# A change to a kernel

A Trainium2 kernel in Tile for eight cores. Each change is traced through the code before it is run; then its result is given, and at the end why.

## The inputs

From the reference program:

~~~python
D_MODEL = 1024
BATCH = 1
SEQ = 2048
DEPTH = 1
D_CONV = 512
CONV_K = 3
N_HEADS = 8
HEAD_DIM = 64
D_ATTN = N_HEADS * HEAD_DIM
N_IDX_HEADS = 8
IDX_DIM = 64
TOPK_MAX = 256
Q_BLOCK = 128
N_BUCKETS = 32
MAX_EXACT = 16
MAX_DISTANCE = 128
D_FF = -(-8 * D_MODEL // (3 * 256)) * 256
EPS = 1e-6
PROJ_SIZES = (
    D_CONV, D_CONV, D_CONV,
    D_ATTN, HEAD_DIM, HEAD_DIM,
    N_IDX_HEADS * IDX_DIM, IDX_DIM,
    N_IDX_HEADS,
    D_MODEL, D_MODEL,
)
N_PROJ = int(sum(PROJ_SIZES))
PROJ_SPLITS = [int(v) for v in np.cumsum(PROJ_SIZES)[:-1]]
kernel_name = "hybrid_shortconv_dsa_gated_block"
_drawn_inputs = setup_float32
def setup_float32(seed: int = 0) -> dict:
    key = jax.random.key(0)
    ks = jax.random.split(key, 16)
    f32 = jnp.float32
    nrm = lambda k, shape, scale: jax.random.normal(k, shape, f32) * scale
    return {
        "x": nrm(ks[0], (BATCH, SEQ, D_MODEL), 1.0),
        "g_mix": 1.0 + nrm(ks[1], (DEPTH, D_MODEL), 0.02),
        "w_in": nrm(ks[2], (DEPTH, D_MODEL, N_PROJ), D_MODEL ** -0.5),
        "b_gate": nrm(ks[3], (DEPTH, 2 * D_MODEL), 0.02),
        "conv_w": nrm(ks[4], (DEPTH, CONV_K, D_CONV), CONV_K ** -0.5),
        "w_branch_a": nrm(ks[5], (DEPTH, D_CONV, D_MODEL), D_CONV ** -0.5),
        "w_branch_b": nrm(ks[6], (DEPTH, D_ATTN, D_MODEL), D_ATTN ** -0.5),
        "w_out": nrm(ks[7], (DEPTH, D_MODEL, D_MODEL), D_MODEL ** -0.5),
        "rel_bias": nrm(ks[8], (N_BUCKETS, N_HEADS), 0.5),
        "g_ffn": 1.0 + nrm(ks[9], (DEPTH, D_MODEL), 0.02),
        "w_ffn_gate": nrm(ks[10], (DEPTH, D_MODEL, D_FF), D_MODEL ** -0.5),
        "w_ffn_up": nrm(ks[11], (DEPTH, D_MODEL, D_FF), D_MODEL ** -0.5),
        "w_ffn_down": nrm(ks[12], (DEPTH, D_FF, D_MODEL), D_FF ** -0.5),
        "g_final": 1.0 + nrm(ks[13], (D_MODEL,), 0.02),
    }
def setup_float32(seed=0):
    import zlib
    import numpy as np
    out = dict(_drawn_inputs(seed))
    spreads = {}
    factors = {'b_gate': 8.0, 'rel_bias': 3.096, 'g_ffn': 4.255, 'g_final': 2.743}
    for name, (base, spread) in spreads.items():
        noise = np.random.default_rng([zlib.crc32(name.encode()), seed]).standard_normal(out[name].shape)
        drawn = base * np.exp(spread * noise) if base else spread * noise
        out[name] = __import__('jax').numpy.asarray(drawn.astype(out[name].dtype))
    for name, factor in factors.items():
        out[name] = (out[name] * factor).astype(out[name].dtype)
    return out
def setup_inputs():
    return {k: jnp.asarray(v).astype(jnp.bfloat16) for k, v in setup_float32(0).items()}
~~~

## The kernel

This version passes the check below.

~~~python
import math
from contextlib import ExitStack
import numpy as np
import ml_dtypes
import concourse.bass as bass
from concourse import mybir
from concourse.libnrt import PhysicalAddress, get_dma_mask_from_physical, logical_to_physical_core_id
BF = mybir.dt.bfloat16
F32 = mybir.dt.float32
F16 = mybir.dt.float16
ALU = mybir.AluOpType
AF = mybir.ActivationFunctionType
AX = mybir.AxisListType
S, D, H, DFF, TOPK = 2048, 1024, 8, 2816, 256
NFB = DFF // 128
EPS = 1e-6
BIG = 1e30
N_ITER = 10
SAFE = 60.0
GROUPS = [list(range(8))]
def input_shard_spec():
    return {}
def _bucket(n):
    n = np.maximum(n, 0)
    with np.errstate(divide="ignore"):
        large = 16 + (
            np.log(np.maximum(n, 1).astype(np.float32) / np.float32(16))
            / np.float32(math.log(8.0))
            * np.float32(16)
        ).astype(np.int32)
    return np.where(n < 16, n, np.minimum(large, 31))
def _tables():
    u = np.arange(-124, 260)
    oh = np.zeros((4, 32, u.size), np.float32)
    for i in range(4):
        bk = _bucket(i + 128 - u)
        oh[i] = bk[None, :] == np.arange(32)[:, None]
    oh = oh.reshape(128, u.size)
    oh = np.concatenate([oh[:, 112 - 16 * c : 380 - 16 * c] for c in range(8)]).astype(ml_dtypes.bfloat16)
    c, sl, b, i = np.meshgrid(np.arange(8), np.arange(2), np.arange(8), np.arange(16), indexing="ij")
    t = (1024 * sl + 128 * b + 16 * c + i).reshape(-1)
    n = (t + 1).astype(np.float64)
    big = n > TOPK
    k = np.where(big, TOPK, 1)
    tok = np.zeros((S, 8), np.float32)
    ncols = np.where(t < 1024, 1024.0, 2048.0)
    tok[:, 0] = ncols / n
    tok[:, 1] = np.sqrt((k - 1) / (n - k + 1)) * 1.001 + 1e-3
    tok[:, 2] = np.sqrt((n - k) / k) * 1.001 + 1e-3
    tok[:, 3] = np.where(big, 3e38, -1e20)
    tok[:, 4] = np.where(big, 1e-30, 1e6)
    tok[:, 5] = (t >= 2).astype(np.float32)
    tok[:, 6] = t % 1024
    r = np.arange(128)
    ct = np.zeros((128, 272), np.float32)
    ct[:, 0:128] = np.eye(128)
    ct[:, 128:144] = r[:, None] % 16 == np.arange(16)
    ct[:, 144:272] = r[:, None] == r // 16
    return oh, tok, ct.astype(ml_dtypes.bfloat16)
def _to_rank0(tc, cc, arm, dst, src, sems, store):
    def phys(r):
        return logical_to_physical_core_id(arm.logical - arm.logical % 8 + r, arm.node_id_4 & 1, trn_type="TRN2")
    me = arm.logical % 8
    assert phys(me) == arm.pa.phys
    masks = [get_dma_mask_from_physical(phys(r), phys(0)) for r in range(8)]
    to = PhysicalAddress.from_phys(phys(0))
    if me == 0:
        cc.wait_entry_barrier(synchronizes=[dst])
        store(0, src)
        for r in (1, 2, 4, 5, 6, 7, 3):
            cc.wait_inc(sems[r - 1], masks[r].bit_count(), acquire=[dst[:, r]])
            store(r, dst[:, r])
        return
    cc.remote_dma(dst[:, me], src, remote_sem=sems[me - 1], pid=to.pnc, routing_id=to.rid, dma_engine_mask=masks[me])
def kernel(tc, ins, outs):
    nc = tc.nc
    V, A, G, PE, SP = nc.vector, nc.scalar, nc.gpsimd, nc.tensor, nc.sync
    out = outs[0]
    x = ins["x"][0]
    w_in = ins["w_in"][0].rearrange("(c p) n -> p c n", p=128)
    wa_d = ins["w_branch_a"][0].rearrange("(c p) n -> p c n", p=128)
    wb_d = ins["w_branch_b"][0].rearrange("(c p) n -> p c n", p=128)
    wo_d = ins["w_out"][0].rearrange("(c p) n -> p c n", p=128)
    wg_d = ins["w_ffn_gate"][0].rearrange("(c p) n -> p c n", p=128)
    wu_d = ins["w_ffn_up"][0].rearrange("(c p) n -> p c n", p=128)
    wd_d = ins["w_ffn_down"][0].rearrange("(c p) n -> p c n", p=128)
    oh_np, tok_np, ct_np = _tables()
    tok_d = nc.inline_tensor(tok_np, name="tok_tab")
    oh_d = nc.inline_tensor(oh_np, name="oh_tab")
    id_d = nc.inline_tensor(ct_np, name="id_tab")
    pid = nc.partition_id()
    ET = mybir.EngineType
    with ExitStack() as st:
        const = st.enter_context(tc.sbuf_pool(name="const", bufs=1))
        wp = st.enter_context(tc.sbuf_pool(name="wp", bufs=7))
        big = st.enter_context(tc.psum_pool(name="big", bufs=2))
        acc = st.enter_context(tc.psum_pool(name="acc", bufs=4))
        att_cm = tc.sbuf_pool(name="att", bufs=1)
        att = att_cm.__enter__()
        order = tc.manual_schedule(engines={ET.PE, ET.Activation, ET.DVE})
        order.__enter__()
        def cst(shape, dt, name, **kw):
            return const.tile(shape, dt, name=name, **kw)
        def at(shape, dt, name, **kw):
            return att.tile(shape, dt, name=name, **kw)
        def small(name, n=1):
            return const.tile([128, n], F32, name=name)
        def pacc(shape=(128, 512), dt=F32):
            return acc.tile(list(shape), dt, name="acc", tag="acc")
        def pbig():
            return big.tile([128, 1024], F32, name="big", tag="big")
        def wload(src, c, n, after=None, late=False):
            if late:
                t = ffp.tile([128, c, n], BF, name="wf", tag="wf", bufs=4)
            else:
                t = wp.tile([128, c, n], BF, name="w", tag="w")
            d = SP.dma_start(out=t[:], in_=src)
            if after is not None:
                tc.add_manual_dep(d.ins, after.ins.name, mybir.DependencyInfo(mybir.DependencyClass.Sync, mybir.DependencyReason.DATA), reason="send first")
            return t
        xs = [cst([128, D], BF, f"x{s}") for s in range(2)]
        xh = at([32, D], BF, "xh", tag="T7")
        gmix = cst([128, D], BF, "gmix", tag="gmix")
        gffn = cst([128, D], BF, "gffn")
        tok = [cst([128, 8], F32, f"tok{s}") for s in range(2)]
        ones = cst([128, 128], BF, "ones")
        ones1 = ones[0:1, :]
        relb = cst([128, 32, 8], BF, "relb")
        ctab = cst([128, 272], BF, "ctab")
        ident, own16, headrow = ctab[:, 0:128], ctab[:, 128:144], ctab[0:8, 144:272]
        oh = at([128, 268], BF, "oh")
        rel4 = cst([128, 8], BF, "rel4")
        r31 = cst([128, 8], BF, "r31")
        prow = cst([28, 128], BF, "prow")
        mhalf, phalf, iota8, hflag = small("mhalf"), small("phalf"), small("iota8", 8), small("hflag")
        w_kvi = at([128, 8, 712], BF, "w_kvi", tag="T6")
        xb = x.rearrange("(b t) d -> b t d", t=128)
        for s in range(2):
            SP.dma_start(out=xs[s][:], in_=xb[8 * s : 8 * s + 8, bass.ds(pid * 16, 16), :])
        SP.dma_start(out=gmix[:], in_=ins["g_mix"][0].partition_broadcast(128))
        tiny = small("tiny")
        V.memset(tiny[:], 1.0)
        A.activation(tiny[:], tiny[:], AF.Square)
        A.dma_start(out=ctab[:], in_=id_d[:, :])
        A.dma_start(out=xh[0:2, :], in_=x[bass.ds((pid * 16 + 2046) % 2048, 2), :])
        A.dma_start(out=xh[2:32, :], in_=xb[bass.ds((pid * 16 + 126) // 128, 15), bass.ds((pid * 16 + 126) % 128, 2), :])
        for lo, hi in ((0, 128), (640, 712), (128, 640)):
            SP.dma_start(out=w_kvi[:, :, lo:hi], in_=w_in[:, :, 2048 + lo : 2048 + hi])
        w_q = wload(w_in[:, :, 1536:2048], 8, 512)
        for i in range(4):
            SP.dma_start(out=rel4[32 * i : 32 * i + 32, :], in_=ins["rel_bias"][:, :])
        SP.dma_start(out=relb[:].rearrange("p b h -> p (b h)"), in_=ins["rel_bias"][:, :].flatten().partition_broadcast(128))
        SP.dma_start(out=r31[:], in_=ins["rel_bias"][31, :].partition_broadcast(128))
        SP.dma_start(out=prow[0:12, :], in_=ins["conv_w"][0].rearrange("k (c p) -> (k c) p", p=128))
        SP.dma_start(out=prow[12:28, :], in_=ins["b_gate"][0].rearrange("(c p) -> c p", p=128))
        SP.dma_start(out=oh[:], in_=oh_d[bass.ds(pid * 128, 128), :])
        SP.dma_start(out=hflag[:], in_=tok_d[bass.ds(pid * 256, 1), 5].partition_broadcast(128))
        for s in (1, 0):
            SP.dma_start(out=tok[s][:], in_=tok_d[bass.ds(pid * 256 + 128 * s, 128), :])
        warm = cst([128, 512], BF, "warm", tag="on")
        V.memset(warm[:], 0.0)
        for _ in range(23):
            ps = pacc()
            PE.matmul(ps[:], warm[:, 0:128], warm[:], start=True, stop=True)
        V.memset(mhalf[:], -0.5)
        V.memset(phalf[:], 0.5)
        V.memset(ones[:], 1.0)
        G.iota(iota8[:], pattern=[[1, 8]], base=0, channel_multiplier=0, allow_small_or_imprecise_dtypes=True)
        vw = at([128, 16, 65], BF, "vw")
        V.memset(vw[:, :, 64:65], 1.0)
        iota = at([128, 1024], F16, "iota", tag="T5")
        G.iota(iota[:], pattern=[[1, 1024]], base=0, channel_multiplier=0, allow_small_or_imprecise_dtypes=True)
        past, tri = at([128, 1024], BF, "past"), at([128, 1024], BF, "tri")
        def rms(src, gb, dst, p, tag, sq="A", halves=1):
            ss, rs = small(f"ss{tag}"), small(f"rs{tag}")
            if sq == "A":
                A.activation(dst, src, AF.Square, accum_out=ss[:p, :])
            else:
                V.scalar_tensor_tensor(dst, src, 1.0, src, ALU.mult, ALU.mult, accum_out=ss[:p, :])
            V.tensor_scalar(ss[:p, :], ss[:p, :], 1.0 / D, EPS, ALU.mult, ALU.add)
            G.tensor_tensor(rs[:p, :], ss[:p, :], mhalf[:p, :], ALU.pow)
            def scale(k):
                n = D // halves
                sl = slice(n * k, n * k + n)
                V.scalar_tensor_tensor(dst[:, sl], src[:, sl], rs[:p, :], gb[:p, sl], ALU.mult, ALU.mult)
            return scale
        hs = [cst([128, D], BF, f"h{s}") for s in range(2)]
        hh = at([32, D], BF, "hh", tag="T8")
        hT = cst([128, 8, 288], BF, "hT")
        hTg = hT[:].rearrange("p c (g t) -> p c g t", t=18)
        def transposed(src, dst, copies):
            for k in range(2):
                tp = pacc([128, 4, 128], BF)
                for c in range(4):
                    PE.transpose(tp[:, c, :], src[:, 512 * k + 128 * c : 512 * k + 128 * c + 128], ident)
                copies[k](dst[:, 4 * k : 4 * k + 4], tp[:].rearrange("p c (g t) -> p c g t", t=16) if len(dst.shape) == 4 else tp[:])
        sc0 = rms(xs[0][:], gmix, hs[0][:], 128, "m0", halves=2)
        sc1 = rms(xs[1][:], gmix, hs[1][:], 128, "m1", halves=2)
        sc0(0), sc0(1), sc1(0), sc1(1)
        sch = rms(xh[:], gmix, hh[:], 32, "mh")
        transposed(hs[0], hTg[:, :, 0:8, 2:18], (A.copy, A.copy))
        transposed(hs[1], hTg[:, :, 8:16, 2:18], (A.copy, V.tensor_copy))
        def mm_cols(ps, wt, lo, n, halo=False):
            if not halo:
                ps = ps.rearrange("n (g t) -> n g t", t=16)
            for c in range(8):
                PE.matmul(ps, wt[:, c, lo : lo + n], hT[:, c, :] if halo else hTg[:, c, :, 2:18], start=c == 0, stop=c == 7)
        mine = at([64, 3, 256], BF, "mine")
        every = at([64, 8, 3, 256], BF, "every", tag="T0")
        for i, lo in ((1, 640), (0, 0), (2, 64)):
            ps = pacc([64, 256])
            mm_cols(ps[:], w_kvi, lo, 64)
            last = (A.copy if i == 1 else V.tensor_copy)(mine[:, i, :], ps[:])
        sch(0)
        with tc.collective(replica_groups=GROUPS, shared_outs=[every[:]], sems=1) as cc:
            cc.remote_dma_broadcast_einops(
                every[:].rearrange("p r i t -> p r (i t)"), mine[:].rearrange("p i t -> p (i t)"),
                remote_sem=cc.sems[0], repeat="R p f -> S p R f")
            cc.wait_inc(cc.sems[0], 16, acquire=[every[:]])
        w_g = [wload(w_in[:, :, 2760 + 512 * i : 3272 + 512 * i], 8, 512, after=last if i == 0 else None) for i in range(2)]
        w_cx = wload(w_in[:, :, 1024:1536], 8, 512)
        w_cc = wload(w_in[:, :, 512:1024], 8, 512)
        w_cb = wload(w_in[:, :, 0:512], 8, 512)
        w_g += [wload(w_in[:, :, 2760 + 512 * i : 3272 + 512 * i], 8, 512) for i in range(2, 4)]
        SP.dma_start(out=gffn[:], in_=ins["g_ffn"][0].partition_broadcast(128))
        w_a = wload(wa_d, 4, 1024)
        w_b = wload(wb_d, 4, 1024)
        w_o = [wload(wo_d[:, :, 512 * i : 512 * i + 512], 8, 512) for i in range(2)]
        iqG = at([64, 16, 8, 16], BF, "iqG")
        qT = at([128, 4, 256], BF, "qT")
        rdiff = cst([128, 8], F32, "rdiff")
        rhi = cst([128, 8], BF, "rhi")
        V.tensor_tensor(rdiff[:], rel4[:], r31[:], ALU.subtract)
        V.tensor_copy(rhi[:], rdiff[:])
        bd = cst([128, 4, 8], BF, "bd")
        V.memset(bd[:], 0.0)
        for i in range(4):
            V.tensor_copy(bd[32 * i : 32 * i + 32, i, :], rhi[32 * i : 32 * i + 32, :])
        wsum = at([128, 2, 1152], BF, "wsum")
        G.memset(wsum[:], 0.0)
        iwT = at([8, 256], BF, "iwT")
        ps = pacc([8, 256])
        mm_cols(ps[:], w_kvi, 704, 8)
        V.tensor_copy(iwT[:], ps[:])
        for b in range(4):
            ps = pacc([128, 256])
            mm_cols(ps[:], w_kvi, 128 + 128 * b, 128)
            for par in range(2):
                (V.tensor_copy if par else A.copy)(iqG[:, :, 2 * b + par, :], ps[64 * par : 64 * par + 64, :].rearrange("p (g t) -> p g t", t=16))
        tp = pacc([128, 8, 32], BF)
        for c in range(8):
            PE.transpose(tp[:, c, :], hh[:, 128 * c : 128 * c + 128], ctab[0:32, 0:32])
        V.tensor_copy(hTg[:, :, :, 0:2], tp[:].rearrange("p c (g t) -> p c g t", t=2))
        ps = pacc([128, 2, 8, 16])
        PE.matmul(ps[:].rearrange("p s g t -> p (s g t)"), headrow, iwT[:], start=True, stop=True)
        for s in range(2):
            V.tensor_tensor(wsum[:, s].rearrange("p (g x) -> p g x", x=144)[:, :, 0:16], ps[:, s], own16[:, None, :].broadcast_to([128, 8, 16]), ALU.mult)
        for b in range(4):
            ps = pacc([128, 256])
            mm_cols(ps[:], w_q, 128 * b, 128)
            A.mul(qT[:, b, :], ps[:], 0.125)
        biasT = at([128, 2, 4, 32], BF, "biasT")
        def bias_unit():
            ps = pacc([128, 2, 4, 4, 8])
            for j in range(2):
                for g in range(4):
                    o = 128 * (1 - j) + 12 - 4 * g
                    PE.matmul(ps[:, j, g], oh[:, o : o + 128], bd[:].rearrange("p i h -> p (i h)"), start=j == 0 and g == 0, stop=True, skip_group_check=True)
            for par in range(2):
                for j in range(2):
                    V.tensor_copy(biasT[:, par, :, 16 * j : 16 * j + 16], ps[:, j].rearrange("p g i h -> p h (g i)")[:, par::2])
        pT = cst([128, 28], F32, "pT")
        pTh = cst([128, 16], F32, "pTh")
        yaT = cst([128, 4, 256], BF, "yaT")
        cv = {}
        def conv_part(b, k):
            halo = k < 2
            ps = pacc([128, 288 if halo else 256])
            mm_cols(ps[:], (w_cx, w_cc, w_cb)[k], 128 * b, 128, halo=halo)
            t = const.tile([128, 288], F32, name=f"cv{k}", tag=f"cv{k}", bufs=1 if k == 2 else 2)
            A.copy(t[:, : 288 if halo else 256], ps[:])
            cv[k] = t
            if k == 1:
                u = cv[0]
                uv = u[:].rearrange("p (g t) -> p g t", t=18)
                y = const.tile([128, 16, 16], F32, name="y", tag="y", bufs=1)
                cv["y"] = y
                G.tensor_tensor(u[:], u[:], t[:], ALU.mult)
                G.tensor_scalar(uv[:, 0, 0:2], uv[:, 0, 0:2], hflag[:], None, ALU.mult)
                G.tensor_scalar(y[:], uv[:, :, 0:16], pT[:, b : b + 1], None, ALU.mult)
                tv = t[:, 0:256].rearrange("p (g t) -> p g t", t=16)
                for d in (1, 2):
                    G.tensor_scalar(tv, uv[:, :, d : 16 + d], pT[:, 4 * d + b : 4 * d + b + 1], None, ALU.mult)
                    G.tensor_tensor(y[:], y[:], tv, ALU.add)
            if k == 2:
                G.tensor_tensor(yaT[:, b, :], t[:, 0:256], cv["y"][:].rearrange("p g t -> p (g t)"), ALU.mult)
        ev = every[:].rearrange("p r i (b t) -> p i b r t", t=16)
        wins = [at([128 - 64 * i, 2048], BF, f"win{i}") for i in range(2)]
        wv = at([64, 2048], BF, "wv", tag="T4")
        def spread(dst, lo, i, s, eng):
            o = dst[lo : lo + 64, 1024 * s : 1024 * s + 1024].rearrange("p (b r t) -> p b r t", r=8, t=16)
            eng(o, ev[:, i, 8 * s : 8 * s + 8])
        sqq = cst([128, 1024], BF, "sqq", tag="mt")
        sqk = cst([128, 2048], BF, "sqk", tag="xr0")
        bmax, nmax, lim, prod, flag = small("bmax"), small("nmax", 2), small("lim"), small("prod", 4), small("flag")
        nmb, okb = cst([128, 2], BF, "nmb"), cst([1, 1], BF, "okb")
        unsafe = cst([1, 1], mybir.dt.int32, "unsafe")
        def squares():
            G.tensor_tensor(sqq[:], qT[:].rearrange("p h t -> p (h t)"), qT[:].rearrange("p h t -> p (h t)"), ALU.mult)
            G.tensor_tensor(sqk[:], wins[0][:], wins[0][:], ALU.mult)
        def norms():
            ps = big.tile([128, 24], F32, name="big", tag="big")
            for c in range(24):
                src = sqq[:, 128 * c : 128 * c + 128] if c < 8 else sqk[:, 128 * c - 1024 : 128 * c - 896]
                PE.matmul(ps[:, c : c + 1], src, ones[:, 0:1], start=True, stop=True, skip_group_check=True)
            V.tensor_reduce(nmb[:, 0:1], ps[:, 0:8], AX.X, ALU.max)
            V.tensor_reduce(nmb[:, 1:2], ps[:, 8:24], AX.X, ALU.max)
        def bias_bound():
            bd2 = cst([128, 32, 8], F32, "bd2", tag="on")
            V.tensor_tensor(bd2[:], relb[:], r31[:, None, :].broadcast_to([128, 32, 8]), ALU.subtract)
            V.tensor_reduce(bmax[:], bd2[:].rearrange("p b h -> p (b h)"), AX.X, ALU.max, apply_absolute_value=True)
            V.tensor_scalar(lim[:], bmax[:], -1.0, SAFE, ALU.mult, ALU.add)
            V.tensor_scalar(lim[:], lim[:], 0.0, None, ALU.max)
            V.tensor_tensor(lim[:], lim[:], lim[:], ALU.mult)
        def safety():
            ps = big.tile([1, 2, 128], BF, name="big", tag="big")
            for k in range(2):
                PE.transpose(ps[:, k, :], nmb[:, k : k + 1], ident)
            yield
            V.tensor_reduce(prod[0:1, 0:2], ps[:], AX.X, ALU.max)
            V.scalar_tensor_tensor(prod[0:1, 2:3], prod[0:1, 0:1], 0.5, prod[0:1, 1:2], ALU.mult, ALU.mult)
            V.tensor_tensor(okb[:], prod[0:1, 2:3], lim[0:1, :], ALU.is_lt)
            yield
            pf = big.tile([128, 1], F32, name="big", tag="big")
            PE.matmul(pf[:], ones1, okb[:], start=True, stop=True)
            V.tensor_scalar(unsafe[:], okb[:], -1.0, 1.0, ALU.mult, ALU.add)
            yield
            V.tensor_copy(flag[:], pf[:])
            yield
        bias_bound()
        class Sl:
            pass
        sl = [Sl(), Sl()]
        for s in range(2):
            o = sl[s]
            o.W = 1024 * (s + 1)
            o.ng = o.W // 512
            o.raw = at([128, o.W], F32, f"raw{s}", tag=("T3", "T6")[s])
            o.st6 = at([128, o.ng, 6], F32, f"st6{s}")
            for n in ("mu", "e2", "sd", "lo", "wd", "sa", "sb", "y", "ny", "nz", "dd", "hi", "chi", "thr"):
                setattr(o, n, small(f"{n}{s}"))
            o.mv, o.v8 = small(f"mv{s}", 2), small(f"v8{s}", 8)
            o.cn, o.c2 = small(f"cn{s}", N_ITER), small(f"c2{s}", N_ITER)
        need = small("need")
        V.memset(need[:], sl[0].W - 2 * TOPK + 0.5)
        def scores(s, relu_dve, extra=None):
            o = sl[s]
            q = 2 * s
            items = [[(q, 7, 512, 0), (q, 6, 512, 512)], [(q, 5, 512, 0), (q, 4, 512, 512)],
                      [(q, 3, 512, 0), (q, 2, 384, 512), (q, 0, 128, 896)],
                      [(q, 1, 256, 0), (q + 1, 7, 512, 512), (q + 1, 5, 256, 256)],
                      [(q + 1, 6, 384, 0), (q + 1, 4, 128, 384)]]
            items += [[(q, g, 512, 0), (q, g - 1, 512, 512)] for q in range(2 * s) for g in (7, 5, 3, 1)]
            n = len(items)
            lasts = {}
            for i, it in enumerate(items):
                for k, (q, g, w, at_) in enumerate(it):
                    lasts[q] = (i, k)
            rts, scs = {}, {}
            def dots(i):
                d = pbig()
                w_ = 0
                for q, g, w, a in items[i]:
                    PE.matmul(d[:, a : a + w], iqG[:, 8 * s + g].rearrange("p h t -> p (h t)"),
                              wins[1][0:64, 512 * q : 512 * q + w], start=True, stop=True, skip_group_check=True)
                    w_ = max(w_, a + w)
                r = att.tile([128, 1024], BF, name="r", tag="r", bufs=6)
                if relu_dve(i):
                    V.tensor_scalar(r[:, 0:w_], d[:, 0:w_], 0.0, None, ALU.max)
                else:
                    A.activation(r[:, 0:w_], d[:, 0:w_], AF.Relu)
                rts[i] = r
            def sums(i):
                r = rts.pop(i)
                done = []
                for k, (q, g, w, a) in enumerate(items[i]):
                    new = q not in scs
                    if new:
                        scs[q] = pacc()
                    last = lasts[q] == (i, k)
                    PE.matmul(scs[q][:, 0:w], wsum[:, s, 128 * g : 128 * g + 128], r[:, a : a + w], start=new, stop=last, skip_group_check=True)
                    if last:
                        done.append(q)
                for q in done:
                    z = 512 * (q - 2 * s)
                    if z >= 0:
                        V.tensor_tensor(scs[q][:], scs[q][:], past[:, z : z + 512], ALU.mult)
                    V.bn_stats(o.st6[:, q, :], scs[q][:])
                ready.extend(done)
            def masked(g):
                sc = scs.pop(g)
                q = 512 * (g - o.ng + 2)
                if q >= 0:
                    PE.matmul(sc[:], ident, tri[:, q : q + 512], start=False, stop=True, skip_group_check=True)
                A.copy(o.raw[:, 512 * g : 512 * g + 512], sc[:])
            ready, held = [], []
            for i in range(0, n, 2):
                dots(i)
                if i + 1 < n:
                    dots(i + 1)
                if i >= 2:
                    sums(i - 2), sums(i - 1)
                for g in held:
                    masked(g)
                held, ready[:] = list(ready), []
                if extra and i in extra:
                    extra[i]()
            for i in range((n - 1) // 2 * 2, n):
                sums(i)
            for g in held:
                masked(g)
            V.bn_aggr(o.mv[:], o.st6[:].rearrange("p g s -> p (g s)"))
            def fin():
                for g in list(scs):
                    masked(g)
            return fin
        def bracket(s):
            o, tk = sl[s], tok[s]
            mv, mu, e2, sd = o.mv, o.mu, o.e2, o.sd
            V.tensor_scalar(mu[:], mv[:, 0:1], tk[:, 0:1], None, ALU.mult)
            V.scalar_tensor_tensor(e2[:], mv[:, 0:1], mv[:, 0:1], mv[:, 1:2], ALU.mult, ALU.add)
            V.tensor_scalar(e2[:], e2[:], tk[:, 0:1], None, ALU.mult)
            V.tensor_tensor(sd[:], mu[:], mu[:], ALU.mult)
            V.tensor_tensor(e2[:], e2[:], sd[:], ALU.subtract)
            V.tensor_scalar(e2[:], e2[:], 0.0, None, ALU.max)
            with tc.high_priority():
                G.tensor_tensor(sd[:], e2[:], phalf[:], ALU.pow)
            V.tensor_scalar(o.wd[:], tk[:, 1:2], tk[:, 2:3], None, ALU.add)
            def rest():
                V.tensor_scalar(o.lo[:], sd[:], tk[:, 1:2], -1.0, ALU.mult, ALU.mult)
                V.tensor_tensor(o.lo[:], o.lo[:], mu[:], ALU.add)
                V.tensor_scalar(o.wd[:], o.wd[:], sd[:], tk[:, 4:5], ALU.mult, ALU.add)
                V.reciprocal(o.sa[:], o.wd[:])
                V.tensor_scalar(o.sb[:], o.lo[:], o.sa[:], -1.0, ALU.mult, ALU.mult)
            return rest
        def normalized(s):
            o = sl[s]
            o.s16 = at([128, o.W], F16, f"s16{s}", tag=("TL2", "TL1")[s])
            o.j = at([128, o.W], F16, f"j16{s}", tag=("T5", "T0")[s])
            n = 1024
            A.activation(o.s16[:, 0:n], o.raw[:, 0:n], AF.Relu, bias=o.sb[:], scale=o.sa[:])
            if s:
                V.tensor_scalar(o.raw[:, n:], o.raw[:, n:], o.lo[:], 0.0, ALU.subtract, ALU.max)
                V.tensor_scalar(o.s16[:, n:], o.raw[:, n:], o.sa[:], None, ALU.mult)
            V.memset(o.y[:], 0.5)
        def clamped(s, k):
            o = sl[s]
            h = slice(k * o.W // 2, (k + 1) * o.W // 2)
            if s and k:
                A.mul(o.raw[:, h], o.raw[:, h], o.sa[:])
            else:
                A.activation(o.raw[:, h], o.raw[:, h], AF.Relu if s else AF.Identity, bias=o.sb[:], scale=o.sa[:])
        def search(s, *its):
            o = sl[s]
            for i in its:
                V.tensor_scalar(o.j[:], o.s16[:], o.y[:], 0.0, ALU.is_ge, ALU.add, accum_out=o.cn[:, i : i + 1])
                V.tensor_scalar(o.dd[:], o.cn[:, i : i + 1], float(TOPK), 0.5, ALU.is_ge, ALU.subtract)
                V.scalar_tensor_tensor(o.y[:], o.dd[:], 2.0 ** -(i + 1), o.y[:], ALU.mult, ALU.add)
        def search0(*its):
            o = sl[0]
            for i in its:
                if i == 0:
                    V.memset(o.ny[:], -0.5)
                y, z = ((o.ny, o.nz), (o.nz, o.ny))[i % 2]
                A.activation(o.j[:], o.s16[:], AF.Sign, bias=y[:], accum_out=o.cn[:, i : i + 1])
                A.activation(o.dd[:], o.cn[:, i : i + 1], AF.Sign, bias=need[:])
                A.activation(z[:], o.dd[:], AF.Identity, bias=y[:], scale=-(2.0 ** -(i + 2)))
        def to_dve(n):
            o = sl[0]
            V.tensor_scalar(o.y[:], (o.ny, o.nz)[n % 2][:], -1.0, None, ALU.mult)
            V.tensor_scalar(o.cn[:, 0:n], o.cn[:, 0:n], 0.5, float(o.W // 2), ALU.mult, ALU.add)
        def finish_top(s):
            o = sl[s]
            V.tensor_scalar(o.hi[:], o.y[:], 2.0 ** -(N_ITER + 1), None, ALU.add)
            V.scalar_tensor_tensor(o.c2[:], o.cn[:], float(TOPK), o.cn[:], ALU.is_lt, ALU.mult)
            vm = at([128, o.W], F32, f"vm{s}", tag=("T5", "T0")[s])
            V.scalar_tensor_tensor(vm[:], o.s16[:], o.hi[:], o.raw[:], ALU.is_lt, ALU.mult)
            yield
            V.tensor_reduce(o.chi[:], o.c2[:], AX.X, ALU.max)
            V.max(o.v8[:], vm[:])
            yield
            V.tensor_scalar(o.chi[:], o.chi[:], -1.0, float(TOPK - 1), ALU.mult, ALU.add)
            V.tensor_scalar(o.chi[:], o.chi[:], 7.0, None, ALU.min)
            V.scalar_tensor_tensor(o.v8[:], iota8[:], o.chi[:], o.v8[:], ALU.is_ge, ALU.mult)
            V.tensor_reduce(o.thr[:], o.v8[:], AX.X, ALU.max)
            V.tensor_tensor(o.thr[:], o.thr[:], tok[s][:, 3:4], ALU.min)
            o.sel = at([128, o.W], BF, f"sel{s}", tag=("T7", "TL0")[s])
            V.tensor_scalar(o.sel[:], o.raw[:], o.thr[:], None, ALU.is_ge)
            yield
        def flip_mask(s, q, eng):
            o = sl[s]
            if q == 0:
                o.mT = at([128, o.W // 128, 128], BF, f"mT{s}", tag=("T8", "T4")[s])
            ps = pacc([128, 8, 128], BF)
            for g in range(8):
                PE.transpose(ps[:, g, :], o.sel[:, 1024 * q + 128 * g : 1024 * q + 128 * g + 128], ident)
            eng(o.mT[:, 8 * q : 8 * q + 8, :], ps[:])
        gate = cst([128, 16, 256], BF, "gate")
        mg = cst([128, 8, 256], BF, "mg")
        def gate_unit(b):
            ps = pacc([128, 256])
            mm_cols(ps[:], w_g[b // 4], 128 * (b % 4), 128)
            A.activation(gate[:, b, :], ps[:], AF.Tanh, bias=pTh[:, b : b + 1], scale=0.5)
            if b % 4 == 3:
                G.tensor_scalar(gate[:, b - 3 : b + 1, :], gate[:, b - 3 : b + 1, :], 0.5, 0.5, ALU.mult, ALU.add)
        def a_unit(b):
            ps = pacc([128, 2, 256])
            for e in range(2):
                for c in range(4):
                    PE.matmul(ps[:, e, :], w_a[:, c, 128 * (b + e) : 128 * (b + e) + 128], yaT[:, c, :], start=c == 0, stop=c == 3)
            V.tensor_tensor(gate[:, b : b + 2, :], gate[:, b : b + 2, :], ps[:], ALU.mult)
        units = [lambda b=b: gate_unit(b) for b in range(6)]
        for b in range(4):
            units += [lambda b=b, k=k: conv_part(b, k) for k in range(3)]
            units += [lambda b=b: gate_unit(b) for b in (6 + 2 * b, 7 + 2 * b)]
        units += [lambda b=b: gate_unit(b) for b in (14, 15)] + [lambda b=b: a_unit(b) for b in range(0, 8, 2)]
        def fill(n, keep=0):
            for _ in range(min(n, len(units) - keep)):
                units.pop(0)()
        attnT = cst([128, 4, 256], BF, "attnT")
        def exact(s, on):
            W, nch = 1024 * (s + 1), 8 * (s + 1)
            sel = sl[s].sel
            L = at([128, W], F32, "xl", tag="T0")
            P = at([128, W], BF, "xp", tag="T5")
            off = at([128, W], F32, "xo", tag="T6")
            PT = at([128, 16, 128], BF, "xt", tag="T3")
            zb = at([128, 288], BF, "xz")
            m, den = small(f"xm{s}"), small(f"xd{s}")
            V.tensor_scalar(off[:], sel[:], 1.0, BIG, ALU.subtract, ALU.mult)
            for h in range(8):
                hp, par = divmod(h, 2)
                hs_ = slice(64 * par, 64 * par + 64)
                V.memset(zb[:], 0.0)
                V.tensor_copy(zb[:, 128:160], biasT[:, par, hp, :])
                for g in range(W // 512):
                    ps = pacc()
                    near = [c for c in range(4 * g, 4 * g + 4) if c - 8 * s >= -1]
                    PE.matmul(ps[:], qT[hs_, hp, 128 * s : 128 * s + 128], wins[0][hs_, 512 * g : 512 * g + 512], start=True, stop=not near, skip_group_check=True)
                    for c in near:
                        o, z = 128 * (c - 4 * g), 128 - 16 * (c - 8 * s)
                        PE.matmul(ps[:, o : o + 128], zb[:, z : z + 128], ident, start=False, stop=True, skip_group_check=True)
                    V.tensor_tensor(L[:, 512 * g : 512 * g + 512], ps[:], sel[:, 512 * g : 512 * g + 512], ALU.mult)
                V.tensor_tensor(L[:], L[:], off[:], ALU.add)
                V.tensor_reduce(m[:], L[:], AX.X, ALU.max)
                V.tensor_scalar(m[:], m[:], -1.0, None, ALU.mult)
                A.activation(P[:], L[:], AF.Exp, bias=m[:], accum_out=den[:])
                for q in range(nch // 8):
                    tp = pacc([128, 8, 128], BF)
                    for g in range(8):
                        PE.transpose(tp[:, g, :], P[:, 1024 * q + 128 * g : 1024 * q + 128 * g + 128], ident)
                    V.tensor_copy(PT[:, 8 * q : 8 * q + 8, :], tp[:])
                ps = pacc([128, 64])
                for c in range(nch):
                    PE.matmul(ps[:], PT[:, c, :], vw[:, c, 0:64], start=c == 0, stop=c == nch - 1)
                V.reciprocal(den[:], den[:])
                V.tensor_scalar(on[:, hp, par, :], ps[:], den[:], None, ALU.mult)
        def attend(s, extra=None):
            ob = sl[s]
            nch = 8 * (s + 1)
            o = [pacc([128, 4, 65]) for _ in range(2)]
            pms = {}
            def qk(c):
                j = c - 8 * s
                lo = 16 * max(j, 0)
                n = 128 - lo
                b0, b1 = (16 if j < 0 else 0), (16 if j == 7 else 32)
                L = pbig()
                Lv = L[:].rearrange("p (a x) -> p a x", a=2)[:, :, 0 : 4 * n].rearrange("p a (h t) -> p a h t", h=4)
                for par in range(2):
                    PE.matmul(Lv[:, par], wins[0][64 * par : 64 * par + 64, 128 * c : 128 * c + 128],
                              qT[64 * par : 64 * par + 64, :, 128 * s + lo : 128 * s + 128], start=True, stop=j < -1, skip_group_check=True)
                if j >= -1:
                    for par in range(2):
                        PE.matmul(Lv[:, par, :, 0 : b1 - b0], ident, biasT[:, par, :, b0:b1], start=False, stop=True, skip_group_check=True)
                p = att.tile([128, 8, 128], BF, name="p", tag="r", bufs=6)
                pm = att.tile([128, 8, 128], BF, name="pm", tag="r", bufs=6)
                if lo:
                    G.memset(pm[:, :, 0:lo], 0.0)
                A.activation(p[:, :, lo:].rearrange("p (a h) t -> p a h t", a=2), Lv, AF.Exp, scale=flag[:])
                V.tensor_tensor(pm[:, :, lo:], p[:, :, lo:], ob.mT[:, c, None, lo:].broadcast_to([128, 8, n]), ALU.mult)
                pms[c] = pm
            def pv(c):
                pm = pms.pop(c)
                for par in range(2):
                    for hp in range(4):
                        PE.matmul(o[par][:, hp, :], pm[:, 4 * par + hp, :], vw[:, c, :], start=c == 0 and hp == 0, stop=c == nch - 1, skip_group_check=True)
            for c in range(0, nch, 2):
                qk(c), qk(c + 1)
                if c:
                    pv(c - 2), pv(c - 1)
                if extra and c in extra:
                    extra[c]()
            pv(nch - 2), pv(nch - 1)
            rec = small(f"rec{s}", 8)
            on = att.tile([128, 4, 2, 64], BF, name=f"on{s}", tag=f"on{s}")
            for par in range(2):
                V.reciprocal(rec[:, 4 * par : 4 * par + 4], o[par][:, :, 64])
                V.tensor_tensor(on[:, :, par, :], o[par][:, :, 0:64], rec[:, 4 * par : 4 * par + 4, None].broadcast_to([128, 4, 64]), ALU.mult)
            def flip():
                ps = pacc([128, 4, 128], BF)
                for hp in range(4):
                    PE.transpose(ps[:, hp, :], on[:, hp].rearrange("p a d -> p (a d)"), ident)
                V.tensor_copy(attnT[:, :, 128 * s : 128 * s + 128], ps[:])
            return flip, on
        x1 = [cst([128, D], F32, f"x1{s}", tag=f"xr{s}") for s in range(2)]
        h2T = cst([128, 8, 2, 128], BF, "h2T")
        sf, x1g = [small(f"sf{s}", 2) for s in range(2)], {}
        def post_b(s, b):
            cs = slice(128 * s, 128 * s + 128)
            ps = pacc([128, 4, 128])
            for e in range(4):
                for c in range(4):
                    PE.matmul(ps[:, e, :], w_b[:, c, 128 * (b + e) : 128 * (b + e) + 128], attnT[:, c, cs], start=c == 0, stop=c == 3)
            t = const.tile([128, 4, 128], F32, name="mt", tag="mt", bufs=1)
            V.tensor_tensor(t[:], gate[:, 8 + b : 12 + b, cs], ps[:], ALU.mult)
            G.tensor_tensor(mg[:, b : b + 4, cs], t[:], gate[:, b : b + 4, cs], ALU.add)
        def post_o(s, n):
            cs = slice(128 * s, 128 * s + 128)
            ps = pacc()
            for c in range(8):
                PE.matmul(ps[:], mg[:, c, cs], w_o[n][:, c, :], start=c == 0, stop=c == 7)
            h = slice(512 * n, 512 * n + 512)
            V.tensor_tensor(x1[s][:, h], ps[:], xs[s][:, h], ALU.add)
            if n == 0:
                x1g[s] = at([128, D], F32, f"x1g{s}", tag=("T0", "T6")[s])
            A.activation(hs[s][:, h], x1[s][:, h], AF.Square, accum_out=sf[s][:, n : n + 1])
            (V if n else G).tensor_tensor(x1g[s][:, h], x1[s][:, h], gffn[:, h], ALU.mult)
        def post_n(s):
            V.tensor_tensor(sf[s][:, 0:1], sf[s][:, 0:1], sf[s][:, 1:2], ALU.add)
            V.tensor_scalar(sf[s][:, 0:1], sf[s][:, 0:1], 1.0 / D, EPS, ALU.mult, ALU.add)
            G.tensor_tensor(sf[s][:, 1:2], sf[s][:, 0:1], mhalf[:], ALU.pow)
            V.tensor_scalar(hs[s][:, 0:512], x1g[s][:, 0:512], sf[s][:, 1:2], None, ALU.mult)
            A.activation(hs[s][:, 512:D], x1g[s][:, 512:D], AF.Copy, scale=sf[s][:, 1:2])
        def post_t(s):
            transposed(hs[s], h2T[:, :, s, :], (A.copy, V.tensor_copy))
        def ffw(q):
            n = min(512, DFF - 512 * q)
            return [wload(d[:, :, 512 * q : 512 * q + n], 8, n, late=q > 1) for d in (wg_d, wu_d)]
        def ffn_slot(q, ws, b, s):
            pg, pu = pacc([128, 4, 128]), pacc([128, 4, 128])
            for w, p in zip(ws, (pg, pu)):
                for e in range(4):
                    for c in range(8):
                        PE.matmul(p[:, e, :], w[:, c, 128 * (b + e) : 128 * (b + e) + 128], h2T[:, c, s, :], start=c == 0, stop=c == 7)
            f = 4 * q + b
            sg = ffp.tile([128, 4, 128], F32, name="sg", tag="sg", bufs=3)
            A.activation(sg[:], pg[:], AF.Silu)
            V.tensor_tensor(ff[:, f : f + 4, s, :], sg[:], pu[:], ALU.mult)
        def ffn_both(q, ws, b):
            pg, pu = pacc([128, 2, 256]), pacc([128, 2, 256])
            for w, p in zip(ws, (pg, pu)):
                for e in range(2):
                    for c in range(8):
                        PE.matmul(p[:, e, :], w[:, c, 128 * (b + e) : 128 * (b + e) + 128], h2T[:, c].rearrange("p s t -> p (s t)"), start=c == 0, stop=c == 7)
            f = 4 * q + b
            sg = ffp.tile([128, 2, 256], F32, name="sg", tag="sg", bufs=3)
            A.activation(sg[:], pg[:], AF.Silu)
            V.tensor_tensor(ff[:, f : f + 2].rearrange("p f s t -> p f (s t)"), sg[:], pu[:], ALU.mult)
        for s in range(2):
            spread(wins[1], 0, 1, s, V.tensor_copy)
        V.tensor_scalar(past[:], iota[:], tok[1][:, 6:7], None, ALU.is_le)
        V.tensor_scalar(tri[:], iota[:], tok[1][:, 6:7], -BIG, ALU.is_gt, ALU.mult)
        ps = pacc([128, 28], BF)
        PE.transpose(ps[:], prow[:], ctab[0:28, 0:28])
        V.tensor_copy(pT[:], ps[:])
        V.tensor_scalar(pTh[:], pT[:, 12:28], 0.5, None, ALU.mult)
        for lo in (0, 64):
            for s in range(2):
                spread(wins[0], lo, 0, s, G.tensor_copy)
        for s in range(2):
            spread(wv, 0, 2, s, G.tensor_copy)
        def values():
            for q in range(2):
                ps = pacc([128, 8, 64], BF)
                for g in range(8):
                    c = 8 * q + g
                    PE.transpose(ps[:, g, :], wv[:, 128 * c : 128 * c + 128], ctab[0:64, 0:64])
                A.copy(vw[:, 8 * q : 8 * q + 8, 0:64], ps[:])
        fin1 = scores(1, lambda i: i % 2 == 1, {
            2: bias_unit,
            6: values,
            10: squares,
        })
        r1 = bracket(1)
        def begin(s, fin, rest):
            fin()
            rest()
            normalized(s)
        fin0 = scores(0, lambda i: i == 2, {
            0: lambda: (fill(1), begin(1, fin1, r1), fill(1)),
            2: lambda: (search(1, 0), fill(1)),
            4: lambda: (norms(), search(1, 1), clamped(1, 0), fill(1)),
        })
        search(1, 2)
        r0 = bracket(0)
        fill(1)
        fin0()
        fill(1)
        search(1, 3)
        clamped(1, 1)
        r0()
        search(1, 4)
        fill(1)
        normalized(0)
        safe = safety()
        for i in range(5, N_ITER):
            search(1, i)
            fill(1)
            if i < 9:
                search0(i - 5)
            if i > 5:
                fill(1)
            if i < 7:
                next(safe)
        for k, _ in enumerate(finish_top(1)):
            fill(1)
            if k == 0:
                search0(4)
                fill(2)
            if k == 1:
                next(safe)
                fill(1)
        flip_mask(1, 0, V.tensor_copy)
        next(safe)
        to_dve(5)
        danger = nc.values_load(unsafe[0:1, 0:1], min_val=0, max_val=1)
        f0 = finish_top(0)
        flip1, on1 = attend(1, {
            0: lambda: (search(0, 5), flip_mask(1, 1, A.copy), fill(1)), 2: lambda: (search(0, 6, 7), fill(1)),
            4: lambda: (search(0, 8), clamped(0, 0), fill(1)), 6: lambda: (search(0, 9), clamped(0, 1), fill(1)),
            8: lambda: (next(f0), fill(1)), 10: lambda: (next(f0), fill(1)), 12: lambda: (next(f0), fill(1)),
            14: lambda: (fill(1), flip_mask(0, 0, V.tensor_copy))})
        flip0, on0 = attend(0)
        fill(3)
        with tc.If(danger > 0):
            exact(1, on1)
            exact(0, on0)
        flip1()
        flip0()
        fill(99, 0)
        post_b(1, 0), post_b(1, 4), post_b(0, 0)
        post_o(1, 0), post_o(1, 1)
        post_b(0, 4)
        post_n(1)
        post_o(0, 0), post_o(0, 1)
        post_t(1)
        post_n(0)
        ws0 = ffw(0)
        ws1 = ffw(1)
        att_cm.__exit__(None, None, None)
        ffp = st.enter_context(tc.sbuf_pool(name="ffp", bufs=1))
        ff = ffp.tile([128, NFB, 2, 128], BF, name="ff")
        ffn_slot(0, ws0, 0, 1)
        ffn_slot(1, ws1, 0, 1)
        post_t(0)
        gfin = cst([128, D], BF, "gfin", tag="gmix")
        G.dma_start(out=gfin[:], in_=ins["g_final"][:].partition_broadcast(128))
        ffn_slot(0, ws0, 0, 0)
        ffn_slot(1, ws1, 0, 0)
        wds = []
        for q in range(2, 6):
            ws = ffw(q)
            for d in ((), (0, 1, 2), (3, 4), (5,))[q - 2]:
                wds.append(wload(wd_d[:, 4 * d : min(4 * d + 4, NFB), :], min(4, NFB - 4 * d), 1024))
            for b in range(0, min(4, NFB - 4 * q), 2):
                ffn_both(q, ws, b)
        fin = [ffp.tile([128, 8, D], BF, name=f"fin{s}") for s in range(2)]
        with tc.collective(replica_groups=GROUPS, shared_outs=[f[:] for f in fin], sems=14) as c2:
            for s in range(2):
                x2 = ffp.tile([128, D], F32, name="x2", tag="x2")
                xg = ffp.tile([128, D], F32, name="xg", tag="xg")
                o = ffp.tile([128, D], BF, name=f"o{s}")
                sp = small(f"sp{s}", 3)
                rs = small(f"rs{s}")
                for i, (lo, n) in enumerate(((0, 512), (512, 256), (768, 256))):
                    sl = slice(lo, lo + n)
                    ps = pacc()
                    for f in range(NFB):
                        PE.matmul(ps[:, 0:n], ff[:, f, s, :], wds[f // 4][:, f % 4, sl], start=f == 0, stop=f == NFB - 1)
                    V.tensor_tensor(x2[:, sl], ps[:, 0:n], x1[s][:, sl], ALU.add)
                    A.activation(o[:, sl], x2[:, sl], AF.Square, accum_out=sp[:, i : i + 1])
                    V.tensor_tensor(xg[:, sl], x2[:, sl], gfin[:, sl], ALU.mult)
                V.tensor_tensor(sp[:, 0:1], sp[:, 0:1], sp[:, 1:2], ALU.add)
                V.tensor_tensor(sp[:, 0:1], sp[:, 0:1], sp[:, 2:3], ALU.add)
                V.tensor_scalar(sp[:, 0:1], sp[:, 0:1], 1.0 / D, EPS, ALU.mult, ALU.add)
                G.tensor_tensor(rs[:], sp[:, 0:1], mhalf[:], ALU.pow)
                V.tensor_scalar(o[:, 0:640], xg[:, 0:640], rs[:], None, ALU.mult)
                A.activation(o[:, 640:D], xg[:, 640:D], AF.Copy, scale=rs[:])
                rows = out[0, 1024 * s : 1024 * s + 1024, :].rearrange("(b r i) f -> b r i f", b=8, r=8)
                def store(r, src):
                    SP.dma_start(out=rows[:, r], in_=src)
                for arm in tc.SwitchCoreId([ET.Pool, ET.SP], n=256):
                    _to_rank0(tc, c2, arm, fin[s][:], o[:], c2.sems[7 * s : 7 * s + 7], store)
        order.__exit__(None, None, None)
~~~

## The check

Each version is built for the chip and then run in the instruction-level simulator with its race detector on. The run must end, and the outputs must be finite and agree with the reference within bounds. A version can fail by a data race, a semaphore race, a deadlock, NaN or inf, wrong values, a read of memory that it has not written, or a refusal by the build. The simulator fills memory that was never written with NaN and refuses most reads of bytes that still belong to an earlier tile. Tile gives a tile its slot at its first write; tiles of one tag take their slots in the order in which the code first writes them, while other ready work may be reordered; a deadlock over slots is found when the kernel is built.

## Change 1, to the kernel above

~~~diff
--- before.py
+++ after.py
@@ -347,7 +347,7 @@
             o.ng = o.W // 512
             o.raw = at([128, o.W], F32, f"raw{s}", tag=("T3", "T6")[s])
             o.st6 = at([128, o.ng, 6], F32, f"st6{s}")
-            for n in ("mu", "e2", "sd", "lo", "wd", "sa", "sb", "y", "ny", "nz", "dd", "hi", "chi", "thr"):
+            for n in ("mu", "e2", "sd", "nlo", "wd", "sa", "sb", "y", "ny", "nz", "dd", "hi", "chi", "thr"):
                 setattr(o, n, small(f"{n}{s}"))
             o.mv, o.v8 = small(f"mv{s}", 2), small(f"v8{s}", 8)
             o.cn, o.c2 = small(f"cn{s}", N_ITER), small(f"c2{s}", N_ITER)
@@ -429,19 +429,16 @@
             mv, mu, e2, sd = o.mv, o.mu, o.e2, o.sd
             V.tensor_scalar(mu[:], mv[:, 0:1], tk[:, 0:1], None, ALU.mult)
             V.scalar_tensor_tensor(e2[:], mv[:, 0:1], mv[:, 0:1], mv[:, 1:2], ALU.mult, ALU.add)
-            V.tensor_scalar(e2[:], e2[:], tk[:, 0:1], None, ALU.mult)
             V.tensor_tensor(sd[:], mu[:], mu[:], ALU.mult)
-            V.tensor_tensor(e2[:], e2[:], sd[:], ALU.subtract)
-            V.tensor_scalar(e2[:], e2[:], 0.0, None, ALU.max)
+            V.scalar_tensor_tensor(e2[:], e2[:], tk[:, 0:1], sd[:], ALU.mult, ALU.subtract)
             with tc.high_priority():
-                G.tensor_tensor(sd[:], e2[:], phalf[:], ALU.pow)
+                G.tensor_scalar(sd[:], e2[:], 0.0, 0.5, ALU.max, ALU.pow)
             V.tensor_scalar(o.wd[:], tk[:, 1:2], tk[:, 2:3], None, ALU.add)
             def rest():
-                V.tensor_scalar(o.lo[:], sd[:], tk[:, 1:2], -1.0, ALU.mult, ALU.mult)
-                V.tensor_tensor(o.lo[:], o.lo[:], mu[:], ALU.add)
+                V.scalar_tensor_tensor(o.nlo[:], sd[:], tk[:, 1:2], mu[:], ALU.mult, ALU.subtract)
                 V.tensor_scalar(o.wd[:], o.wd[:], sd[:], tk[:, 4:5], ALU.mult, ALU.add)
                 V.reciprocal(o.sa[:], o.wd[:])
-                V.tensor_scalar(o.sb[:], o.lo[:], o.sa[:], -1.0, ALU.mult, ALU.mult)
+                V.tensor_tensor(o.sb[:], o.nlo[:], o.sa[:], ALU.mult)
             return rest
         def normalized(s):
             o = sl[s]
@@ -450,7 +447,7 @@
             n = 1024
             A.activation(o.s16[:, 0:n], o.raw[:, 0:n], AF.Relu, bias=o.sb[:], scale=o.sa[:])
             if s:
-                V.tensor_scalar(o.raw[:, n:], o.raw[:, n:], o.lo[:], 0.0, ALU.subtract, ALU.max)
+                V.tensor_scalar(o.raw[:, n:], o.raw[:, n:], o.nlo[:], 0.0, ALU.add, ALU.max)
                 V.tensor_scalar(o.s16[:, n:], o.raw[:, n:], o.sa[:], None, ALU.mult)
             V.memset(o.y[:], 0.5)
         def clamped(s, k):
@@ -687,17 +684,15 @@
                     c = 8 * q + g
                     PE.transpose(ps[:, g, :], wv[:, 128 * c : 128 * c + 128], ctab[0:64, 0:64])
                 A.copy(vw[:, 8 * q : 8 * q + 8, 0:64], ps[:])
-        fin1 = scores(1, lambda i: i % 2 == 1, {
-            2: bias_unit,
-            6: values,
-            10: squares,
-        })
+        units.insert(5, bias_unit)
+        units.insert(7, values)
+        fin1 = scores(1, lambda i: i % 2 == 1, {10: squares})
         r1 = bracket(1)
         def begin(s, fin, rest):
             fin()
             rest()
             normalized(s)
-        fin0 = scores(0, lambda i: i == 2, {
+        fin0 = scores(0, lambda i: False, {
             0: lambda: (fill(1), begin(1, fin1, r1), fill(1)),
             2: lambda: (search(1, 0), fill(1)),
             4: lambda: (norms(), search(1, 1), clamped(1, 0), fill(1)),
~~~

### Trace

1. Hunks in order.
   - Per-slot tile `lo` is renamed `nlo`, still [128,1] F32 in `const`.
   - `bracket`: two `V` instructions are folded into `scalar_tensor_tensor` on `e2`. The clamp and the root become `G.tensor_scalar(sd[:], e2[:], 0.0, 0.5, ALU.max, ALU.pow)`. `rest()` computes `nlo`, then `sb` as a product.
   - `normalized`: `subtract lo` becomes `add nlo`.
   - `bias_unit` and `values` leave the extras of `scores(1)` and enter `units` at 5 and 7; both use the `acc` PSUM tag and write `biasT` and `vw`.
   - `scores(0)`: the relu of item 2 moves from DVE to ACT; it touches `big` and `r`.

2. Is a read of the old name left? The uses of `o.lo` are the two lines of `rest()` that define it, the `sb` line and the `normalized` line, and all are replaced. `finish_top` uses `hi`, `chi` and `thr`; `clamped` uses `sb` and `sa`. `nlo` is written by `V.scalar_tensor_tensor(o.nlo[:], ...)` in `rest()`, and `begin` calls `rest()` before `normalized(s)`. For slot 0, `r0()` precedes `normalized(0)`. No stale name remains.

3. Are the signs right? Before: lo = -(sd·t1) + mu. Now nlo = sd·t1 - mu = -lo. Old sb = lo·sa·(-1); new sb = nlo·sa, which is equal. Old clamp max(raw - lo, 0); new max(raw + nlo, 0), equal. A masked raw of about -1e30 still clamps to 0.

4. Is the variance the same? Before: e2·t0, minus mu², then max 0. `scalar_tensor_tensor(e2, e2, tk0, sd, mult, subtract)` gives (e2·t0) - sd with sd = mu·mu written by the instruction before it. The order of operands matches the use of this instruction in `rms` and `search`: (in0 op scalar) op in1. It writes `e2` in place element by element on one [128,1] column, so no overlap hazard arises. Then the first operation of `G.tensor_scalar` is max with 0 and the second is pow 0.5, so the base is never negative and no NaN appears; 0 to 0.5 is 0. For n=1, wd is then t4 = 1e6, so the reciprocal is finite.

5. Is the new `G` operand form legal? Source and destination are SBUF F32 [128,1], so GpSimd touches no PSUM. `tensor_scalar` with two immediates already runs on `G` in `gate_unit`, and `ALU.pow` on `G` in `rms`. The pairing of the two is new, and the Trainium skill does not say whether pow is taken in that form; the printed lines hold nothing against it. `sd` is read by DVE and then written by Pool: Tile sees these accesses on one tile and adds the semaphore. `phalf` is merely unused by this line.

6. Where do the inserted units land? `units` begins g0..g5. After the inserts: g0, g1, g2, g3, g4, bias (5), g5 (6), values (7), conv... Both callables take no arguments, as `units.pop(0)()` needs.

7. When do they run? `scores(0)` has five items, so i = 0, 2, 4: fills 1+1, 1, 1 give g0..g3. The fill after `bracket(0)` runs g4. The fill after `fin0()` runs bias. The fill after `search(1, 4)` runs g5. The loop at i=5 runs `values`. Then two fills each at i = 6..9 (16 so far), six in the `finish_top(1)` loop (22), eight in `attend` (30), three (33), and `fill(99, 0)` the last.

8. Is anything read before it is written? `biasT` is read first in `attend(1)` at c = 7 (j = -1) and in `exact`. `vw[:, :, 0:64]` is read by the first `pv` in `attend(1)` at c=2. Both writers precede, by nine loop fills or more. `ones` column 64 of `vw` is set by the early memset. The total is 6+20+2+4+2 = 34 units, so one `a_unit` (b = 6) now falls after the `tc.If`. Its reader is `post_b`, whose gate rows 4..7 come after `fill(99, 0)`; closed by that order.

9. Could `values` read a `wv` that has given way? `wv` has tag T4; the next owner is `mT1`, first written in `flip_mask(1, 0, ...)`, after the `finish_top(1)` loop. `values` runs at i=5 of the search loop, earlier in code order. `oh` and `bd` have tags of their own, so `bias_unit` reads live data. `sel1` on TL0 and the T0/T5 users are untouched.

10. Do the acc slots close a cycle? Four slots. In `scores(1)` two demands go away. When bias runs, `fin0()` has already evacuated slot 0's `scs`, so nothing is held long. `values` takes two slots in turn, each freed by `A.copy` right behind its transposes. In `attend`, two slots hold `o`, and each extra needs one at a time, released by the next ACT or DVE instruction. `a_unit` b=6 after the `If` meets no held group but its own, since `o` was read by `rec` and `on`.

11. Does the relu move close a cycle on ACT? ACT order at the start of `scores(0)`: relu 0, relu 1, tanh g0, copies of `fin1`, the Relu of `normalized(1)`, tanh g1, then relu 2. PE's `dots(2)` waits only for relu 0 to free a `big` slot. The `normalized` activation waits for `sb` from DVE, which waits for `sd` from Pool; neither waits for relu 2. `sums(2)` comes after relu 2. Item 2's relu covers w_ = 1024, the whole range written, and AF.Relu equals max with 0. The chain runs forward.

12. Weights: w_g3 takes w_q's slot, w_a takes w_g0's (g0..g3), w_b takes w_g1's (g4..g7), w_o takes w_g2's (g8..g11) and w_cx's. All those readers precede the first reader of the newcomer: the first `a_unit` is position 30 and every gate and conv unit precedes it. No cycle on the `wp` tag.

13. Banks: `bias_unit` writes 256 F32 columns in one bank with one start at its first matmul; the later ones meet cleared bits on disjoint columns and overwrite. The move does not alter this, as the tile owns its slot.

14. Weighing: algebra, order, tags and slots all close. The riskiest new access is the read of `biasT` and `vw` in `attend(1)`, closed by the fill count, which runs them sixth and eighth. What stays open is the legality of max/pow with immediates on Pool. The forecast is a pass.

Verdict before the run: it passes the check (chance of passing: 88 in 100).

### Result

The version was refused by the build.

~~~text
AssertionError: tensor_scalar on nc.gpsimd: op0=max and op1=pow must each be one of bypass, add, subtract, mult, max, min, is_equal, is_gt, is_ge, is_le, is_lt, the Pool engine's TENSOR_SCALAR op set (neuron-cc: NCC_IXCG966 "Instruction engine check failed (Pool)"; a bit-vector op pair is a Vector-engine-only form there, NCC_IBIR766). not_equal and the bit-vector ops run on nc.vector.tensor_scalar; divide, pow, mod and abs_max on neither engine's tensor_scalar
~~~

## Trying a fix

Step 5 of the trace left exactly this open: it noted that pow with immediates in `G.tensor_scalar` was a new pairing. The message confirms it for op0=max and op1=pow: pow is outside Pool's set and in neither engine's tensor_scalar. The root must return to `G.tensor_tensor` with `phalf`, the clamp to `V.tensor_scalar`.

~~~diff
--- before.py
+++ after.py
@@ -432,6 +432,7 @@
             V.tensor_tensor(sd[:], mu[:], mu[:], ALU.mult)
             V.scalar_tensor_tensor(e2[:], e2[:], tk[:, 0:1], sd[:], ALU.mult, ALU.subtract)
+            V.tensor_scalar(e2[:], e2[:], 0.0, None, ALU.max)
             with tc.high_priority():
-                G.tensor_scalar(sd[:], e2[:], 0.0, 0.5, ALU.max, ALU.pow)
+                G.tensor_tensor(sd[:], e2[:], phalf[:], ALU.pow)
             V.tensor_scalar(o.wd[:], tk[:, 1:2], tk[:, 2:3], None, ALU.add)
             def rest():
~~~

Both restored instructions stood in the passing kernel, so their forms build, and the clamp still keeps a negative variance from the root. The folded subtraction, `nlo`, the moved units and the ACT relu stay. The remaining risk is that the refusal came before scheduling, so a slot cycle from the moved `bias_unit` or `values` would show only now. The slot orders appear to run forward, so a pass is likely. Chance of passing: 88 in 100.

The patched version passed the check.

The run confirms that the build accepts the restored root and clamp and that the check passes; the patched version was not run on a chip. The patch cures the fault for the check and gives up folding both into one instruction. "The root must return to `G.tensor_tensor` with `phalf`, the clamp to `V.tensor_scalar`" is too strong for the clamp: max is in Pool's list, so a `G.tensor_scalar` could hold it; no run tried that. For the root, the message bars `pow` from `tensor_scalar` only, so it does not by itself make `G.tensor_tensor` the one possible form.

## Why change 1 failed

Legality goes by instruction and operation together, and one operation outside the set is enough to refuse the pair. The rule comes from the build's message. Before the change, the root was a `tensor_tensor` whose exponent was the column `phalf`, set to 0.5 by `V.memset`, so that set did not apply to it. The clamp was a separate Vector instruction.

On a chip. The build refuses this version, so no program exists and nothing reaches a chip.

The trace in hindsight. Step 5 is where the trace went wrong. It named the new pairing, but then wrote "the printed lines hold nothing against it". The `gate_unit` line uses `ALU.mult, ALU.add`, and the `rms` line is a `tensor_tensor`. Legality of the form and legality of the operation were each shown in a different instruction, and their combination was left to hope. Step 14 named this as the open point and still forecast a pass.

The printed code gave a warning. Every `ALU.pow` in the passing kernel is a `G.tensor_tensor` against `mhalf` or `phalf`, columns filled with a constant, and no `tensor_scalar` on either engine uses `pow`. Constant columns for fixed exponents suggest that the immediate form was not available. Step 5 noted that `phalf` went unused and called it "merely unused".

The counts of steps 7 and 8 hold: 32 units plus 2 make 34, with 33 run before the `tc.If`. The patched version keeps the moved units, the relu on ACT and the sign change to `nlo`, and it passed.

To carry over. When a fold moves an operation such as `pow` from `tensor_tensor` into `tensor_scalar`, check that exact pair of instruction and operation on that engine; seeing each of them in a different passing instruction does not establish it.
